# A change to a kernel

A Trainium2 kernel in Tile. Each change is traced through the code before it is run; then its result is given, and at the end why.

## The inputs

From the reference program:

~~~python
D_MODEL = 1024
BATCH = 1
SEQ = 256
DEPTH = 2
GRID_W = 64
CTX_LEN = 256
HEAD_DIM = D_MODEL // 16
FNET_GROUPS = 4
FNET_GROUP_DIM = D_MODEL // 8
FNET_WIDTH = FNET_GROUPS * FNET_GROUP_DIM
RET_HEADS = 4
RET_QK_DIM = HEAD_DIM
RET_V_DIM = 2 * HEAD_DIM
RET_CHUNK = 128
EVEN_SPLITS = (FNET_WIDTH,
               FNET_WIDTH + RET_HEADS * RET_QK_DIM,
               FNET_WIDTH + 2 * RET_HEADS * RET_QK_DIM,
               FNET_WIDTH + 2 * RET_HEADS * RET_QK_DIM + RET_HEADS * RET_V_DIM)
EVEN_IN_WIDTH = FNET_WIDTH + 2 * RET_HEADS * RET_QK_DIM + 2 * RET_HEADS * RET_V_DIM
EVEN_OUT_WIDTH = FNET_WIDTH + RET_HEADS * RET_V_DIM
DIFF_HEADS = 8
DIFF_V_DIM = 2 * HEAD_DIM
ODD_IN_WIDTH = 3 * DIFF_HEADS * 2 * HEAD_DIM
ODD_OUT_WIDTH = DIFF_HEADS * DIFF_V_DIM
Q_BLOCK = 128
ROPE_BASE = 10000.0
FFN_DIM = 256 * ((8 * D_MODEL // 3 + 255) // 256)
N_EXPERTS = 8
TOP_K = 2
EXPERT_DIM = 7 * D_MODEL // 2
N_MOD = 6
EPS = 1e-6
~~~

The reference program's inputs, by name, type and shape:

~~~text
x: float32 [1, 256, 1024]
c: float32 [1, 1024]
ctx: float32 [1, 256, 1024]
c_ctx: float32 [1024]
w_mod: float32 [2, 1024, 6144]
b_mod: float32 [2, 6144]
w_in_even: float32 [1, 1024, 2048]
w_out_even: float32 [1, 1024, 1024]
ret_decay_fwd: float32 [1, 4]
ret_decay_bwd: float32 [1, 4]
ffn_w1: float32 [1, 1024, 2816]
ffn_w3: float32 [1, 1024, 2816]
ffn_w2: float32 [1, 2816, 1024]
w_in_odd: float32 [1, 1024, 3072]
w_out_odd: float32 [1, 1024, 1024]
q_norm_gain: float32 [1, 64]
k_norm_gain: float32 [1, 64]
lambda_q1: float32 [1, 64]
lambda_k1: float32 [1, 64]
lambda_q2: float32 [1, 64]
lambda_k2: float32 [1, 64]
subln_gain: float32 [1, 128]
w_router: float32 [1, 1024, 8]
moe_w1: float32 [1, 8, 1024, 3584]
moe_w3: float32 [1, 8, 1024, 3584]
moe_w2: float32 [1, 8, 3584, 1024]
~~~

## The kernel

This version passes the check below. Parts that the changes do not touch are left out, as marked.

~~~python
import math
from collections import deque
from contextlib import ExitStack
import numpy as np
import concourse.bacc as bacc
import concourse.bass as bass
import concourse.tile as tile
from concourse import mybir
from concourse.bass_utils import run_bass_kernel_spmd
F32 = mybir.dt.float32
F32R = mybir.dt.float32r
U32 = mybir.dt.uint32
I32 = mybir.dt.int32
AF = mybir.ActivationFunctionType
ALU = mybir.AluOpType
AX = mybir.AxisListType
P = 128
D = 1024
KT = D // P
NC = 256
T = 512
FFN = 2816
NFT = FFN // P
EXP = 8
EDIM = 3584
NF = EDIM // 512
EPS = 1e-6
RAW, RAW0, RAWF, RAW2, RAW3, WS, WS2 = 4, 5, 6, 5, 2, 3, 1
LAM_INIT = 0.8 - 0.6 * float(np.exp(-0.3))
S_DEC, S_QG, S_QGS, S_KG, S_KGS, S_SUB, S_LAM, S_BMOD, S_C, S_WR = np.cumsum(
    [0, 8, 64, 64, 64, 64, 1, 4, 96, 16])
S_END = int(S_WR) + 64
C_ID, C_RC, C_RS, C_R, C_IO, C_TRI, C_END = np.cumsum([0, 128, 128, 128, 128, 128, 128])
def program(ctx, tc, a, out, upto=99, tap=None):
    nc = tc.nc
    V, S, G, TE = nc.vector, nc.scalar, nc.gpsimd, nc.tensor
    if tap is None:
        def tap(*_):
            pass
    def pool(name, bufs=1, **kw):
        return tc.tile_pool(name=name, bufs=bufs, **kw)
    ps = ctx.enter_context(pool("ps", 8, space=bass.MemoryType.PSUM))
    keep = ctx.enter_context(pool("keep"))
    rawp = ctx.enter_context(pool("raw", RAW))
    wsp = ctx.enter_context(pool("ws", WS))
    tmp = ctx.enter_context(pool("tmp", side="right"))
    early = ctx.enter_context(ExitStack())
    xs = [early.enter_context(pool("xc", side="right")).tile([P, KT, NC], F32, name="xc"),
          keep.tile([P, KT, NC], F32, name="xl")]
    def bank(name="ps"):
        return ps.tile([P, 512], F32, tag="ps", name=name)
    def t512(name):
        return tmp.tile([P, 512], F32, tag="t", name=name, bufs=6)
    def split(hi, lo, full, eng=None):
        S.copy(hi, full)
        (eng or V).tensor_tensor(lo, full, hi.bitcast(F32), op=ALU.subtract)
    def mm3(o, wh, wl, xh, xl, first, last, **kw):
        TE.matmul(o, wh, xh, start=first, stop=False, **kw)
        TE.matmul(o, wh, xl, start=False, stop=False, **kw)
        TE.matmul(o, wl, xh, start=False, stop=last, **kw)
    small = keep.tile([P, S_END], F32, name="small")
    nc.sync.dma_start(small, a["small"])
    const = keep.tile([P, C_END], F32, name="const")
    nc.scalar.dma_start(const, a["const"])
    for i in range(2):
        nc.scalar.dma_start(xs[i].rearrange("p k t -> p (k t)"), a["x"][i])
    ident = const[:, C_ID:C_ID + P]
    ones = keep.tile([P, P], F32, name="ones")
    V.memset(ones, 1.0)
    ring, pairs = [], [wsp] * WS
    def buffers(*pools):
        ring[:] = [p for p, n in pools for _ in range(n)]
    def load(src):
        p = ring.pop(0)
        ring.append(p)
        t = p.tile([P, 2048], F32, tag="raw", name="raw")
        nc.sync.dma_start(t, src)
        return t
    class Stream:
        def __init__(self, ahead):
            self.todo, self.ready, self.split_, self.ahead, self.eng = deque(), deque(), deque(), ahead, V
        def add(self, *srcs):
            self.todo.extend(srcs)
        def _more(self):
            t = load(self.todo.popleft())
            self.ready.extend((t, q) for q in range(2))
        def fetch(self, n=None):
            for _ in range(n or not self.ready):
                self._more()
        def prepare(self, n):
            while len(self.split_) < n and (self.ready or self.todo):
                self.fetch()
                t, q = self.ready.popleft()
                p = pairs.pop(0)
                pairs.append(p)
                hi = p.tile([P, 1024], F32R, tag="whi", name="whi")
                lo = p.tile([P, 1024], F32R, tag="wlo", name="wlo")
                split(hi, lo, t[:, 1024 * q:1024 * (q + 1)], self.eng)
                self.split_.append((hi, lo))
        def take(self, ahead=None):
            self.prepare(1 + (self.ahead if ahead is None else ahead))
            return self.split_.popleft()
    W = Stream(1)
    seq = [(e, f) for e in range(EXP) for f in range(NF)]
    def plan_experts():
        for i, at in enumerate(seq + [None]):
            srcs = [a[n][at] for n in ("moe_w1", "moe_w3") if at]
            if i:
                srcs.append(a["moe_w2"][seq[i - 1]])
            W.add(*(b[:, 2048 * h:2048 * (h + 1)] for b in srcs for h in range(2)))
    silu_c = keep.tile([P, KT, 32], F32, name="silu_c")
    V.memset(silu_c, 0.0)
    S.activation(silu_c[:, :, 0:2], small[:, S_C:S_C + 16].rearrange("p (k s) -> p k s", s=2), AF.Silu)
    mods = [keep.tile([P, 48, 2], F32, name=f"mods{l}") for l in range(2)]
    def adaln(l, chunks):
        last = None
        def done(c, row):
            pt = bank("pt")
            for b in range(4):
                TE.transpose(pt[:, P * b:P * (b + 1)], row[:, P * b:P * (b + 1)], ident)
            red = tmp.tile([P, 4, 2], F32, tag="red", name="red", bufs=2)
            V.tensor_reduce(red, pt.rearrange("p (b j s) -> p b s j", b=4, j=4)[:, :, 0:2, :],
                            axis=AX.X, op=ALU.add)
            m = mods[l][:, 4 * c:4 * c + 4, :]
            bm = small[:, S_BMOD + 48 * l + 4 * c:S_BMOD + 48 * l + 4 * c + 4]
            V.tensor_tensor(m, red, bm.unsqueeze(2).to_broadcast([P, 4, 2]), op=ALU.add)
            if c // 2 in (1, 4):
                V.tensor_scalar_add(m, m, 1.0)
        for c in chunks:
            pm = bank("pm")
            for half in range(2):
                w = load(a["w_mod"][l, c, half]).rearrange("p (k n) -> p k n", n=512)
                for j in range(4):
                    TE.matmul(pm[32 * j:32 * j + 32, :], silu_c[:, 4 * half + j, :], w[:, j, :],
                              start=half == 0, stop=half == 1)
                if half == 0:
                    if last:
                        done(*last)
                    yield
            row = t512("row")
            S.copy(row, pm)
            last = c, row
            yield
        done(*last)
        yield
    def run(steps, n=None):
        while n is None or n > 0:
            try:
                next(steps)
            except StopIteration:
                return
            if n is not None:
                n -= 1
    def mod(l, m, kt, s):
        return mods[l][:, 8 * m + kt, s:s + 1]
    def new_acc():
        return tmp.tile([P, T], F32, tag="acc", name="acc", bufs=1)
    def add_square(acc, kt, s, eng=V):
        c = slice(NC * s, NC * (s + 1))
        if kt == 0:
            S.activation(acc[:, c], xs[s][:, kt], AF.Square)
        else:
            sq = t512("sq")[:, :NC]
            S.activation(sq, xs[s][:, kt], AF.Square)
            eng.tensor_tensor(acc[:, c], acc[:, c], sq, op=ALU.add)
    def rsqrt(r, w, scale):
        h = tmp.tile([P, 8], F32, tag="rh", name="rh", bufs=2)[:, :w]
        g = tmp.tile([P, 8], F32, tag="rg", name="rg", bufs=2)[:, :w]
        V.tensor_scalar(h, r, scale, EPS, op0=ALU.mult, op1=ALU.add)
        yield
        V.tensor_scalar(r.bitcast(I32), h.bitcast(I32), -0.5, 1597463007.0, op0=ALU.mult, op1=ALU.add)
        yield
        for _ in range(3):
            V.tensor_mul(g, r, r)
            yield
            V.scalar_tensor_tensor(g, g, -0.5, h, op0=ALU.mult, op1=ALU.mult)
            yield
            V.scalar_tensor_tensor(r, g, 1.5, r, op0=ALU.add, op1=ALU.mult)
            yield
    class Rstd:
        def __init__(self, src, n, cols):
            self.m, self.n = cols // P, n
            self.pt = bank("pt")
            for i in range(self.m):
                TE.transpose(self.pt[:, P * i:P * (i + 1)], src[:, P * i:P * (i + 1)], ident)
        def root(self):
            m = self.m
            r = tmp.tile([P, 4], F32, tag="r4", name="r4", bufs=2)[:, :m]
            V.tensor_reduce(r, self.pt[:, :P * m].rearrange("p (m q) -> p m q", q=P), axis=AX.X, op=ALU.add)
            yield
            yield from rsqrt(r, m, 1.0 / self.n)
            self.r = r
        def chain(self):
            yield from self.root()
            m, r = self.m, self.r
            self.dg = t512("dg").rearrange("p (m q) -> p m q", q=P)[:, :m]
            V.tensor_tensor(self.dg, ident.unsqueeze(1).to_broadcast([P, m, P]),
                            r.unsqueeze(2).to_broadcast([P, m, P]), op=ALU.mult)
            yield
        def get(self):
            pr = bank("pr")[:, :P * self.m]
            TE.matmul(pr, ones, self.dg.rearrange("p m q -> p (m q)"), start=True, stop=True)
            return pr
    def rstd_of(src, n, cols):
        r = Rstd(src, n, cols)
        run(r.chain())
        yield
        yield r.get()
    def modulated(l, m, rstd, kts, kinds, hhi, hlo):
        for kt in kts:
            t = t512("nt")
            cs = [slice(NC * i, NC * (i + 1)) for i in range(len(kinds))]
            for c, s in zip(cs, kinds):
                V.scalar_tensor_tensor(t[:, c], xs[s][:, kt], mod(l, m + 1, kt, s), rstd[:, c],
                                       op0=ALU.mult, op1=ALU.mult)
                yield
            for c, s in zip(cs, kinds):
                shift = mod(l, m, kt, s)
                if kt % 2:
                    S.activation(t[:, c], t[:, c], AF.Identity, bias=shift)
                    S.copy(hhi[:, kt, c], t[:, c])
                    G.tensor_tensor(hlo[:, kt, c], t[:, c], hhi[:, kt, c].bitcast(F32), op=ALU.subtract)
                else:
                    S.activation(hhi[:, kt, c], t[:, c], AF.Identity, bias=shift)
                    V.scalar_tensor_tensor(hlo[:, kt, c], t[:, c], shift, hhi[:, kt, c].bitcast(F32),
                                           op0=ALU.add, op1=ALU.subtract)
                yield
    def together(a, b):
        for _ in a:
            next(b, None)
        run(b)
    def normed_by(acc, n, cols, filler, n1, n2):
        run(filler, n1)
        steps = rstd_of(acc, n, cols)
        next(steps)
        run(filler, n2)
        return next(steps)
    def half_norms(l, m, acc):
        steps = rstd_of(acc[:, :NC], D, NC)
        next(steps)
        hhi, hlo = yield
        rstd = next(steps)
        lat = Rstd(acc[:, NC:], D, NC)
        together(modulated(l, m, rstd, range(KT), (0,), hhi[:, :, :NC], hlo[:, :, :NC]), lat.chain())
        yield
        run(modulated(l, m, lat.get(), range(KT), (1,), hhi[:, :, NC:], hlo[:, :, NC:]))
        yield
    def residual(l, m, dt, po, acc, kinds=(0, 1), eng=V):
        for i, s in enumerate(kinds):
            V.scalar_tensor_tensor(xs[s][:, dt], po[:, NC * i:NC * (i + 1)], mod(l, m, dt, s), xs[s][:, dt],
                                   op0=ALU.mult, op1=ALU.add)
            if acc is not None:
                add_square(acc, dt, s, eng)
    def token_major(hhi, hlo, banks):
        banks.extend(bank("ptm") for _ in range(4))
        for q in range(4):
            wh, wl = W.take()
            for k2 in range(2):
                kt = 2 * q + k2
                c = slice(512 * k2, 512 * (k2 + 1))
                for tt, po in enumerate(banks):
                    tk = slice(P * tt, P * (tt + 1))
                    TE.matmul(po, hhi[:, kt, tk], wh[:, c], start=kt == 0, stop=False)
                    TE.matmul(po, hhi[:, kt, tk], wl[:, c], start=False, stop=False)
                    TE.matmul(po, hlo[:, kt, tk], wh[:, c], start=False, stop=kt == KT - 1)
                yield
    def transposed(po, w, hh, hl, off=0):
        wh, wl = w
        for kt in range(KT):
            c = slice(off + P * kt, off + P * (kt + 1))
            mm3(po, wh[:, c], wl[:, c], hh(kt), hl(kt), kt == 0, kt == KT - 1)
    W.add(*(a["w_in_even"][c, h] for c in (0, 1, 2) for h in range(2)))
    W.add(*(a["w_gate_even"][h] for h in range(2)))
    W.add(*(a["w_out_even"][h] for h in range(4)))
    raw0_st = ExitStack()
    raw0 = raw0_st.enter_context(pool("raw0", RAW0, reuse_waits="tile"))
    buffers((raw0, RAW0), (rawp, RAW))
    acc = new_acc()
    for s in range(2):
        for kt in range(KT):
            add_square(acc, kt, s)
    first = adaln(0, (0, 2))
    run(first, 3)
    steps = rstd_of(acc, D, T)
    next(steps)
    run(first)
    rstd = next(steps)
    W.fetch()
    second = adaln(0, (1, 3))
    ad0 = adaln(0, range(4, 12))
    act = early.enter_context(pool("act", side="right"))
    hhi = act.tile([P, KT, T], F32R, tag="hhi", name="hhi")
    hlo = act.tile([P, KT, T], F32R, tag="hlo", name="hlo")
    run(modulated(0, 0, rstd, range(4), (0, 1), hhi, hlo))
    fb, qb, vb = [], [], []
    fsteps = token_major(hhi, hlo, fb)
    run(fsteps, 2)
    run(second, 2)
    run(fsteps, 1)
    run(second)
    buffers((rawp, RAW))
    run(modulated(0, 0, rstd, range(4, 8), (0, 1), hhi, hlo))
    tap("h0_hi", hhi.bitcast(F32))
    tap("h0_lo", hlo.bitcast(F32))
    run(fsteps)
    raw0_st.close()
    with ExitStack() as st:
        mix = st.enter_context(pool("mix"))
        qz = {n: mix.tile([P, 4, T], F32R, name=f"qz{n}") for n in "hl"}
        for n in "hl":
            G.memset(qz[n].bitcast(F32), 0.0)
        kT = {n: mix.tile([P, 2, T], F32R, name=f"kT{n}") for n in "hl"}
        yf = mix.tile([P, 4, T], F32, name="yf")
        fch = mix.tile([P, 1280], F32R, tag="ath", name="fch")
        fcl = mix.tile([P, 1280], F32R, tag="atl", name="fcl")
        uh = mix.tile([P, 4, 512], F32R, tag="tok", name="uh", bufs=2)
        ul = mix.tile([P, 4, 512], F32R, tag="tok", name="ul", bufs=2)
        fc = load(a["four"])
        split(fch, fcl, fc[:, :1280])
        for tt, po in enumerate(fb):
# ... lines 321 to 323 left out
        def four_a(gr):
            ah = mix.tile([P, 2, T], F32R, tag="fah", name="fah")
            al = mix.tile([P, 2, T], F32R, tag="fal", name="fal")
            for s in range(2):
                pa = bank("pa")
                for t2 in range(2):
                    d = slice(P * gr, P * (gr + 1))
                    n = slice(512 * t2, 512 * (t2 + 1))
                    mm3(pa, uh[:, 2 * s + t2, d], ul[:, 2 * s + t2, d], fch[:, n], fcl[:, n], t2 == 0, t2 == 1)
                pv = pa.rearrange("p (c n) -> p c n", c=2)
                split(ah[:, :, NC * s:NC * (s + 1)], al[:, :, NC * s:NC * (s + 1)], pv)
            return ah, al
        def four_b(gr, ah, al):
            py = bank("py")
            for c in range(2):
                m = slice(1024 + P * c, 1024 + P * (c + 1))
                mm3(py, fch[:, m], fcl[:, m], ah[:, c], al[:, c], c == 0, c == 1)
            S.copy(yf[:, gr], py)
        qsteps = token_major(hhi, hlo, qb)
        run(qsteps, 2)
        run(ad0, 1)
        for gr in range(4):
            ab = four_a(gr)
            if gr < 3:
                run(qsteps, 2)
            run(ad0, 1 if gr < 3 else 2)
            four_b(gr, *ab)
        run(qsteps)
        tap("y0", yf)
        dec = small[:, S_DEC:S_DEC + 8]
        lg = mix.tile([P, 8], F32, name="lg")
        u = mix.tile([P, 8], F32, name="u")
        v2 = mix.tile([P, 8], F32, name="v2")
        w2 = mix.tile([P, 8], F32, name="w2")
        V.tensor_scalar_mul(u, dec, -1.0)
        V.tensor_tensor(u, u, dec, op=ALU.min)
# ... lines 360 to 371 left out
        masks = mix.tile([P, 4, 6, P], F32, name="masks")
        R = const[:, C_R:C_R + P]
        dist = mix.tile([P, 8, P], F32, tag="ath", name="dist")
# ... lines 375 to 380 left out
        for h in range(4):
            lf, lb = lg[:, h:h + 1], lg[:, 4 + h:5 + h]
            ex = mix.tile([P, 7, P], F32, tag="fah", name="ex")
# ... lines 384 to 399 left out
        tok = mix.tile([P, 4, 512], F32, tag="tok", name="qk", bufs=2)
        for tt, po in enumerate(qb):
            r = tok[:, tt]
            if tt < 2:
                S.copy(r, po)
                continue
            pv = po.rearrange("p (h d) -> p h d", d=64)
            rv = r.rearrange("p (h d) -> p h d", d=64)
            t = t512("rt")
            tv = t.rearrange("p (h d) -> p h d", d=64)
            V.tensor_tensor(rv, pv, rc[:, tt - 2].unsqueeze(1).to_broadcast([P, 8, 64]), op=ALU.mult)
            for hf in range(2):
                d, o = slice(32 * hf, 32 * hf + 32), slice(32 - 32 * hf, 64 - 32 * hf)
                V.tensor_tensor(tv[:, :, d], pv[:, :, o],
                                rs[:, tt - 2, d].unsqueeze(1).to_broadcast([P, 8, 32]), op=ALU.mult)
            G.tensor_add(r, r, t)
        def pair(i, pr):
            pt = bank("pt")
            c = slice(256 * i + P * pr, 256 * i + P * (pr + 1))
            for tt in range(4):
                TE.transpose(pt[:, P * tt:P * (tt + 1)], tok[:, tt, c], ident)
            if i == 1:
                S.mul(kT["h"][:, pr], pt, 0.125)
                V.scalar_tensor_tensor(kT["l"][:, pr], pt, 0.125, kT["h"][:, pr].bitcast(F32),
                                       op0=ALU.mult, op1=ALU.subtract)
            else:
                for j in range(2):
                    rows = slice(64 * j, 64 * j + 64)
                    split(qz["h"][rows, 2 * pr + j], qz["l"][rows, 2 * pr + j], pt[rows])
        vsteps = token_major(hhi, hlo, vb)
        run(vsteps, 2)
        run(ad0, 1)
        run(vsteps, 2)
        pair(0, 0)
        pair(1, 0)
        run(vsteps, 2)
        run(ad0, 1)
        pair(0, 1)
        pair(1, 1)
        run(vsteps)
        vh = mix.tile([P, 4, 512], F32R, tag="tok", name="vh", bufs=2)
        vl = mix.tile([P, 4, 512], F32R, tag="tok", name="vl", bufs=2)
        for tt, po in enumerate(vb):
            split(vh[:, tt], vl[:, tt], po)
        if upto <= 2:
            return
        oms = [mix.tile([P, 2, T], F32, tag=f"fa{n}", name=f"om{n}") for n in "hl"]
        spans = []
        for j in range(4):
            off = spans[-1][0].stop if spans else 0
            spans.append((slice(off, off + (T if j < 2 else NC)), 0 if j < 2 else NC))
        def scores(h):
            ah = mix.tile([P, 1536], F32R, tag="ath", name="ah")
            al = mix.tile([P, 1536], F32R, tag="atl", name="al")
            for j, (c, i0) in enumerate(spans):
# ... lines 455 to 461 left out
                if j % 2 == 0:
                    V.tensor_mul(t, pS, mk[:, P:P + n])
                else:
                    V.tensor_mul(t[:, :NC], pS[:, :NC], mk[:, :NC])
                    if n > NC:
# ... lines 467 to 470 left out
        def gate(h):
            pg = bank("pg")
            transposed(pg, W.take(), lambda k: hhi[:, k], lambda k: hlo[:, k])
            sg = t512("sg")
            S.activation(sg, pg, AF.Silu)
            return sg
        def mixed(h, ah, al, sg):
# ... lines 478 to 484 left out
            V.tensor_mul(om, po, sg)
            yield
            steps = rstd_of(sq, P, T)
            next(steps)
            yield
            V.tensor_mul(om, om, next(steps))
            yield
        last = iter(())
        for h in range(4):
            st_ = scores(h)
            run(last, 1)
            sg = gate(h)
            new = mixed(h, *st_, sg)
            run(new, 1)
            run(last)
            last = new
        mh = act.tile([P, KT, T], F32R, tag="hhi", name="mh")
        ml = act.tile([P, KT, T], F32R, tag="hlo", name="ml")
        for kt in range(4):
            split(mh[:, kt], ml[:, kt], yf[:, kt])
        run(ad0, 2)
        run(last, 1)
        run(ad0, 2)
        run(last)
        for kt in range(4, KT):
            split(mh[:, kt], ml[:, kt], oms[kt // 2 - 2][:, kt % 2])
# ... lines 511 to 514 left out
    sf = ctx.enter_context(ExitStack())
    rawf = sf.enter_context(pool("rawf", RAWF, reuse_waits="tile"))
    buffers((rawf, RAWF), (rawp, RAW))
    for g in range(2):
        W.add(a["ffn_13"][g])
# ... lines 520 to 531 left out
    for s in range(2):
        tk = slice(NC * s, NC * (s + 1))
        for i, w in enumerate(ws):
            po = bank("po")[:, :NC]
            transposed(po, w, lambda k: mh[:, k, tk], lambda k: ml[:, k, tk])
            residual(0, 2, KT - 2 + i, po, acc, (s,))
            if s == 1 and i == 0:
                norms = half_norms(0, 3, acc)
                run(norms, 1)
    tap("x0a0", xs[0])
    tap("x0a1", xs[1])
    if upto <= 4:
        return
    ad1 = adaln(1, range(0, 12))
    hhi = act.tile([P, KT, T], F32R, tag="hhi", name="hhi")
    hlo = act.tile([P, KT, T], F32R, tag="hlo", name="hlo")
    run(ad0)
    norms.send((hhi, hlo))
    acc = new_acc()
    fp = sf.enter_context(pool("ffn", 3))
    gg = []
    def ffn_hidden(ft):
        if ft >= NFT:
            return
        if ft % 2 == 0:
            gg.append(tuple(fp.tile([P, 2, T], F32R, tag=f"g{n}", name=f"g{n}") for n in "hl"))
        gh, gl = gg[-1]
        p1, p3 = bank("p1"), bank("p3")
        if ft == 0:
            ws = [W.take() for _ in range(2)]
            for s in range(2):
                tk = slice(NC * s, NC * (s + 1))
                for kt in range(KT):
                    for po, (wh, wl) in zip((p1, p3), ws):
                        c = slice(P * kt, P * (kt + 1))
                        mm3(po[:, tk], wh[:, c], wl[:, c], hhi[:, kt, tk], hlo[:, kt, tk], kt == 0, kt == KT - 1)
                run(norms, 1)
        else:
            for po in (p1, p3):
                transposed(po, W.take(), lambda k: hhi[:, k], lambda k: hlo[:, k])
        sl = t512("sl")
        S.activation(sl, p1, AF.Silu)
        V.tensor_mul(sl, sl, p3)
        split(gh[:, ft % 2], gl[:, ft % 2], sl)
    ffn_hidden(0)
    ffn_hidden(1)
    NG = NFT // 2
    for g in range(NG):
        ffn_hidden(2 * g + 2)
        gh, gl = gg[g]
        if g == NG - 3:
            buffers((rawp, RAW))
        if g == NG - 1:
            ws = [W.take() for _ in range(2)]
            for s in range(2):
                tk = slice(NC * s, NC * (s + 1))
                for dt in range(KT):
# ... lines 589 to 593 left out
                    residual(0, 5, dt, po, acc, (s,))
                    if s == 1 and dt == 3:
                        norms = half_norms(1, 0, acc)
                        run(norms, 1)
            break
        for dt in range(KT):
            if dt % 4 == 0:
                wh, wl = W.take()
            po = bank("po")
            for k in range(2):
                c = slice(256 * (dt % 4) + P * k, 256 * (dt % 4) + P * (k + 1))
                mm3(po, wh[:, c], wl[:, c], gh[:, k], gl[:, k], k == 0, k == 1)
            residual(0, 5, dt, po, None)
        if g > 0:
            run(ad1, 1)
        ffn_hidden(2 * g + 3)
    tap("x0b0", xs[0])
    tap("x0b1", xs[1])
    if upto <= 5:
        return
    sf.close()
    for g in range(4):
        W.add(*(a["w_in_odd"][i, g] for i in ((0, 1, 2) if g else (1, 0, 2))))
    W.add(*(a["w_out_odd"][g] for g in range(4)))
    hhi = act.tile([P, KT, T], F32R, tag="hhi", name="hhi")
    hlo = act.tile([P, KT, T], F32R, tag="hlo", name="hlo")
    run(ad1, 3)
    norms.send((hhi, hlo))
    with ExitStack() as st:
        at = st.enter_context(pool("att"))
        lp = at.tile([P, 2], F32, name="lp")
        for i in range(2):
            V.tensor_mul(lp[:, i:i + 1], small[:, S_LAM + 2 * i:S_LAM + 2 * i + 1],
                         small[:, S_LAM + 2 * i + 1:S_LAM + 2 * i + 2])
        pl = bank("pl")
        TE.matmul(pl[:, 0:2], ones, lp, start=True, stop=True)
        le = at.tile([P, 2], F32, name="le")
        S.activation(le, pl[:, 0:2], AF.Exp)
        lam = at.tile([P, 1], F32, name="lam")
# ... lines 633 to 635 left out
        sub = at.tile([P, 1], F32, name="sub")
        V.tensor_scalar_mul(sub, small[:, S_SUB:S_SUB + 1], 1.0 - LAM_INIT)
        tabs = {}
        for nm, o in (("q", S_QG), ("k", S_KG)):
            t = at.tile([P, 2, 2, 64], F32, name=f"tab_{nm}")
            for i, (cc, g0) in enumerate(((C_RC, o), (C_RS, o + 64))):
                V.tensor_tensor(t[:, i], const[:, cc:cc + P].rearrange("p (t d) -> p t d", t=2),
                                small[:, g0:g0 + 64].unsqueeze(1).to_broadcast([P, 2, 64]), op=ALU.mult)
            tabs[nm] = t
        qzs = [{n: at.tile([P, 2, 2, NC], F32R, name=f"qz{n}{i}") for n in "hl"} for i in range(2)]
# ... lines 646 to 648 left out
        oh = at.tile([P, KT, NC], F32R, name="oh")
        ol = at.tile([P, KT, NC], F32R, name="ol")
        def proj_halves(done):
            ws = [W.take() for _ in range(2)]
            for half in range(2):
                pb = bank("pp")
                for kt in range(KT):
                    wh, wl = ws[kt // 4]
                    c = slice(256 * (kt % 4), 256 * (kt % 4 + 1))
                    for i in range(2):
                        po = pb[:, 256 * i:256 * (i + 1)]
                        tk = slice(NC * half + P * i, NC * half + P * (i + 1))
                        kw = dict(skip_group_check=True)
                        TE.matmul(po, hhi[:, kt, tk], wh[:, c], start=kt == 0 and i == 0, stop=False, **kw)
                        TE.matmul(po, hhi[:, kt, tk], wl[:, c], start=False, stop=False, **kw)
                        TE.matmul(po, hlo[:, kt, tk], wh[:, c], start=False, stop=kt == KT - 1 and i == 1, **kw)
                if half == 0:
                    first = pb
                    yield
            done(0, first)
            done(1, pb)
            yield
        def proj(tiles, done):
            banks = [bank("pp") for _ in range(len(tiles) // 2)]
            for q in range(2):
                wh, wl = W.take()
                for k4 in range(4):
                    kt = 4 * q + k4
                    c = slice(256 * k4, 256 * (k4 + 1))
                    for i, tt in enumerate(tiles):
                        po = banks[i // 2][:, 256 * (i % 2):256 * (i % 2 + 1)]
                        tk = slice(P * tt, P * (tt + 1))
                        f, e = kt == 0 and i % 2 == 0, kt == KT - 1 and i % 2 == 1
                        kw = dict(skip_group_check=True)
                        TE.matmul(po, hhi[:, kt, tk], wh[:, c], start=f, stop=False, **kw)
                        TE.matmul(po, hhi[:, kt, tk], wl[:, c], start=False, stop=False, **kw)
                        TE.matmul(po, hlo[:, kt, tk], wh[:, c], start=False, stop=e, **kw)
                    if kt % 2:
                        yield
            for i, po in enumerate(banks):
                done(tiles[2 * i] // 2, po)
        def normed(nm, half, po):
            sq = t512("sq")
            S.activation(sq, po, AF.Square)
            ss = tmp.tile([P, 8], F32, tag="ss", name="ss", bufs=2)
# ... lines 694 to 715 left out
        def heads(r):
            pt = bank("pt")
            for h in range(2):
                for i in range(2):
                    TE.transpose(pt[:, P * (2 * h + i):P * (2 * h + i + 1)],
                                 r[:, 256 * i + P * h:256 * i + P * (h + 1)], ident)
            return pt.rearrange("p (h t) -> p h t", h=2)
        class Group:
            def __init__(self, g):
                self.kT = {n: at.tile([P, 2, T], F32R, tag=f"kT{n}", name=f"kT{n}", bufs=2) for n in "hl"}
                self.v = {n: at.tile([P, 4, 256], F32R, tag=f"v{n}", name=f"v{n}", bufs=2) for n in "hl"}
                self.qz = qzs[g % 2]
                self.r = {}
                self.q = proj(range(2, 4), lambda half, po: self.norm("q", half, po))
                norm_k = lambda half, po: self.norm("k", half, po)
                self.k = proj(range(4), norm_k) if g else proj_halves(norm_k)
                self.vs = proj(range(4), self.values)
            def norm(self, nm, half, po):
                self.r[nm, half] = normed(nm, half, po)
            def values(self, half, po):
                pv = po.rearrange("p (t c) -> p t c", t=2)
                split(self.v["h"][:, 2 * half:2 * half + 2], self.v["l"][:, 2 * half:2 * half + 2], pv)
            def keys(self, half):
                pt = heads(self.r["k", half])
                tk = slice(NC * half, NC * (half + 1))
                split(self.kT["h"][:, :, tk], self.kT["l"][:, :, tk], pt)
            def queries(self):
                pt = heads(self.r["q", 1])
                for m in range(2):
                    rows = slice(64 * m, 64 * m + 64)
                    hi = self.qz["h"][rows, :, m]
                    S.mul(hi, pt[rows], 0.125)
                    V.scalar_tensor_tensor(self.qz["l"][rows, :, m], pt[rows], 0.125, hi.bitcast(F32),
                                           op0=ALU.mult, op1=ALU.subtract)
        class Attend:
            def __init__(self, g, grp):
                self.g, self.grp, self.probs = g, grp, {}
                self.aT = [None, None]
                self.po = None
            def scores(self, h, qt):
                es, rs_ = [], []
                qz, kT = self.grp.qz, self.grp.kT
                for m in range(2):
# ... lines 759 to 761 left out
                    mx = tmp.tile([P, 1], F32, tag="mx", name="mx", bufs=4)
                    V.tensor_reduce(mx, pS, axis=AX.X, op=ALU.max, negate=True)
                    ex = t512("ex")
                    sm = tmp.tile([P, 1], F32, tag="sm", name="sm", bufs=4)
# ... lines 766 to 773 left out
            def turn(self, h, qt):
                if qt == 0:
                    self.aT[h] = {n: at.tile([P, 4, NC], F32R, tag=f"aT{n}", name=f"aT{n}", bufs=2) for n in "hl"}
                pt = bank("pt")
                for kt in range(4):
                    TE.transpose(pt[:, P * kt:P * (kt + 1)], self.probs[h, qt][:, P * kt:P * (kt + 1)], ident)
                qs = slice(P * qt, P * (qt + 1))
                split(self.aT[h]["h"][:, :, qs], self.aT[h]["l"][:, :, qs], pt.rearrange("p (k q) -> p k q", k=4))
            def mix(self, h):
                if h == 0:
                    self.po = bank("po")
                e = slice(P * h, P * (h + 1))
                v, aT = self.grp.v, self.aT[h]
                for kt in range(4):
                    mm3(self.po[:, NC * h:NC * (h + 1)], v["h"][:, kt, e], v["l"][:, kt, e],
                        aT["h"][:, kt], aT["l"][:, kt], kt == 0, kt == 3)
# ... lines 790 to 868 left out
        early.close()
        raw2 = ctx.enter_context(pool("raw2", RAW2, side="right", reuse_waits="tile"))
        W.fetch(len(W.todo))
        buffers((raw2, RAW2), (rawp, RAW))
# ... lines 873 to 882 left out
        cst = keep.tile([P, EXP], F32, name="cst")
# ... lines 884 to 914 left out
        def part(j, dt):
            wh, wl = ws[dt // 4]
            c = slice(512 * j + P * (dt % 4), 512 * j + P * (dt % 4 + 1))
            po = pos[dt // 2][:, NC * (dt % 2):NC * (dt % 2 + 1)]
            f, e = j == 0 and dt % 2 == 0, j == 1 and dt % 2 == 1
            kw = dict(skip_group_check=True)
            TE.matmul(po, wh[:, c], oh[:, 6 + j], start=f, stop=False, **kw)
            TE.matmul(po, wh[:, c], ol[:, 6 + j], start=False, stop=False, **kw)
            TE.matmul(po, wl[:, c], oh[:, 6 + j], start=False, stop=e, **kw)
        def sums(dt):
            if dt % 4 == 0:
                for tt in range(2):
                    xT[tt, dt // 4] = bank("xT")
            for tt in range(2):
                x_ = xs[1][:, dt, P * tt:P * (tt + 1)]
                TE.matmul(pl[:, 8 * tt:8 * (tt + 1)], x_, wr[:, dt], start=dt == tt == 0, stop=dt == KT - 1 and tt == 1,
                          skip_group_check=True)
                TE.transpose(xT[tt, dt // 4][:, P * (dt % 4):P * (dt % 4 + 1)], x_, ident)
# ... lines 933 to 950 left out
        for tt in range(2):
# ... lines 952 to 962 left out
    W.ahead = WS + WS2 - 1
    mo = ctx.enter_context(pool("moe"))
    rstd = mo.tile([P, 2], F32, name="rstd")
    V.tensor_copy(rstd, pss[:, 0:2])
    run(rsqrt(rstd, 2, 1.0 / D))
    lg2 = mo.tile([P, 2, EXP], F32, name="lg2")
    for tt in range(2):
# ... lines 970 to 973 left out
    m8 = mo.tile([P, 2, 8], F32, name="m8")
    ix = mo.tile([P, 2, 8], U32, name="ix")
    fx = mo.tile([P, 2, 8], F32, name="fx")
    for tt in range(2):
# ... lines 978 to 980 left out
    ohs = [mo.tile([P, 2, EXP], F32, name=f"oh{i}") for i in range(2)]
    sel = mo.tile([P, 2, EXP], F32, name="sel")
# ... lines 983 to 992 left out
    rk = mo.tile([P, 2, EXP], F32, name="rk")
    V.scalar_tensor_tensor(rk, pk[:, 0:16].rearrange("p (t e) -> p t e", t=2), 1.0, sel, op0=ALU.add, op1=ALU.mult)
    V.tensor_scalar_add(rk, rk, -1.0)
    def one_hots(dst, base, experts):
        for e in experts:
            for tt in range(2):
                if base:
                    V.tensor_scalar(dst[:, tt, e], io, float(base), rk[:, tt, e:e + 1],
                                    op0=ALU.add, op1=ALU.is_equal)
                else:
                    V.tensor_scalar(dst[:, tt, e], io, rk[:, tt, e:e + 1], None, op0=ALU.is_equal)
    hot = mo.tile([P, 2, EXP, P], F32R, name="hot")
    one_hots(hot, 0, range(2))
    tm = {n: mo.tile([P, 2, D], F32R, name=f"tm{n}") for n in "hl"}
    for b in range(2):
        for tt in range(2):
# ... lines 1009 to 1013 left out
    comb = mo.tile([P, 2, EXP], F32, name="comb")
    most_i = mo.tile([P, 1], I32, name="most_i")
    def gates():
        one_hots(hot, 0, range(2, EXP))
        g2 = mo.tile([P, 2, 2], F32, name="g2")
# ... lines 1019 to 1023 left out
        for tt in range(2):
# ... lines 1025 to 1028 left out
        for tt in range(2):
            TE.matmul(pc[:, 0:8], ones, sel[:, tt], start=tt == 0, stop=tt == 1)
        mc = mo.tile([P, 1], F32, name="mc")
        V.tensor_reduce(mc, pc[:, 0:8], axis=AX.X, op=ALU.max)
        V.tensor_copy(most_i, mc)
    pT = mo.tile([P, 2, NC], F32R, name="pT")
    gs = mo.tile([P, EXP], F32, name="gs")
    def slots_back(p2):
        pt = bank("pt")
        for i in range(4):
            e, tt = 2 * p2 + i // 2, i % 2
            TE.transpose(pt[:, P * i:P * (i + 1)], hot[:, tt, e].bitcast(F32), ident)
        S.copy(pT, pt.rearrange("p (e t) -> p e t", e=2))
        pg = bank("pg")
        for e in range(2):
            for tt in range(2):
                TE.matmul(pg[:, e:e + 1], hot[:, tt, 2 * p2 + e].bitcast(F32), comb[:, tt, 2 * p2 + e:2 * p2 + e + 1],
                          start=tt == 0, stop=tt == 1)
        V.tensor_copy(gs[:, 2 * p2:2 * p2 + 2], pg[:, 0:2])
    ep = ctx.enter_context(pool("exp"))
    def gather(p2, eng=G):
        res = {n: ep.tile([P, KT, 2 * P], F32R, tag=f"x{n}", name=f"x{n}") for n in "hl"}
# ... lines 1051 to 1068 left out
    def experts(x0, then=None):
        xg, py, gTs = {}, {}, {}
        def hidden(po, e):
            c = slice(P * (e % 2), P * (e % 2 + 1))
            xh, xl = xg[e // 2]["h"], xg[e // 2]["l"]
            for q in range(4):
                wh, wl = W.take()
                for k2 in range(2):
                    kt = 2 * q + k2
                    w = slice(512 * k2, 512 * (k2 + 1))
                    TE.matmul(po, xh[:, kt, c], wh[:, w], start=kt == 0, stop=False)
                    TE.matmul(po, xh[:, kt, c], wl[:, w], start=False, stop=False)
                    TE.matmul(po, xl[:, kt, c], wh[:, w], start=False, stop=kt == KT - 1)
        def turn(i, sl):
            pt = bank("pt")
            for k in range(4):
                TE.transpose(pt[:, P * k:P * (k + 1)], sl[:, P * k:P * (k + 1)], ident)
            gT = {n: ep.tile([P, 4, P], F32R, tag=f"g{n}", name=f"g{n}") for n in "hl"}
            split(gT["h"], gT["l"], pt.rearrange("p (k s) -> p k s", k=4))
            gTs[i] = gT
# ... lines 1089 to 1101 left out
        def rows(e):
            yh = ep.tile([P, D], F32R, tag="yh", name="yh")
            yl = ep.tile([P, D], F32R, tag="yl", name="yl")
            for n in range(2):
                c = slice(512 * n, 512 * (n + 1))
                S.mul(yh[:, c], py[e][n], gs[:, e:e + 1])
                V.scalar_tensor_tensor(yl[:, c], py[e][n], gs[:, e:e + 1], yh[:, c].bitcast(F32),
                                       op0=ALU.mult, op1=ALU.subtract)
            return yh, yl
        def scatter(e, yh, yl):
            for dt in range(KT):
                po = bank("po")[:, :NC]
                c = slice(P * dt, P * (dt + 1))
                TE.matmul(po, yh[:, c], pT[:, e % 2], start=True, stop=False)
                TE.matmul(po, yl[:, c], pT[:, e % 2], start=False, stop=True)
                residual(1, 5, dt, po, None, (1,))
# ... lines 1118 to 1140 left out
        turn(len(seq) - 1, prev)
        finish(len(seq) - 1)
        scatter(EXP - 1, *rows(EXP - 1))
    experts(gather(0, V), gates)
    most = nc.values_load(most_i[0:1, 0:1], min_val=0, max_val=NC)
    with tc.If(most > P):
        one_hots(hot, P, range(EXP))
        plan_experts()
        experts(gather(0))
    nc.sync.dma_start(out, xs[1].rearrange("p k t -> p (k t)"))
def constants():
    c = np.zeros((P, C_END), np.float32)
    c[:, C_ID:C_ID + P] = np.eye(P)
    tok = np.arange(256)
    inv = 10000.0 ** (-np.arange(16) / 16)
    ang = np.concatenate([(tok // 64)[:, None] * inv, (tok % 64)[:, None] * inv], 1)
    cos, sin = np.cos(ang), np.sin(ang)
    rc = np.concatenate([cos, cos], 1).reshape(2, P, 64)
    rs = np.concatenate([-sin, sin], 1).reshape(2, P, 64)
    c[:, C_RC:C_RC + P] = rc.transpose(1, 0, 2).reshape(P, P)
    c[:, C_RS:C_RS + P] = rs.transpose(1, 0, 2).reshape(P, P)
    i = np.arange(P)
    c[:, C_R:C_R + P] = i[None, :] - i[:, None]
    c[:, C_IO:C_IO + P] = i[None, :]
    c[:, C_TRI:C_TRI + P] = i[:, None] < i[None, :]
    f = np.zeros((P, 2048), np.float32)
    n = np.arange(256)
    th = 2 * np.pi * ((n[:, None] * n[None, :]) % 256) / 256
    cs = np.concatenate([np.cos(th), np.sin(th)], 1).reshape(2, P, 512)
    f[:, :1024] = cs.transpose(1, 0, 2).reshape(P, 1024)
    th = 2 * np.pi * ((i[:, None] * i[None, :]) % P) / P
    sc = 1.0 / math.sqrt(256 * 128)
    f[:, 1024:1152] = sc * np.cos(th)
    f[:, 1152:1280] = -sc * np.sin(th)
    return c, f
def lay_out(inputs):
    g = {k: np.asarray(v) for k, v in inputs.items()}
    def cont(v):
        return np.ascontiguousarray(v)
    def kmajor(w, halves=2):
        n = w.shape[1] // 512
        k = KT // halves
        return cont(w.reshape(halves, k, P, n, 512).transpose(3, 0, 2, 1, 4)).reshape(n, halves, P, k * 512)
    def cmajor(w):
        n = w.shape[1] // 256
        return cont(w.reshape(KT, P, n, 2, P).transpose(2, 1, 3, 0, 4)).reshape(n, P, 2048)
    m = {}
    xa = np.concatenate([g["ctx"][0], g["x"][0]], 0)
    m["x"] = cont(xa.reshape(2, NC, KT, P).transpose(0, 3, 2, 1)).reshape(2, P, KT * NC)
    s = np.zeros((P, S_END), np.float32)
    s[:, S_DEC:S_DEC + 4] = g["ret_decay_fwd"][0]
    s[:, S_DEC + 4:S_DEC + 8] = g["ret_decay_bwd"][0]
# ... lines 1193 to 1196 left out
    s[:, S_SUB] = g["subln_gain"][0]
    for j, n in enumerate(("lambda_q1", "lambda_k1", "lambda_q2", "lambda_k2")):
        s[:64, S_LAM + j] = g[n][0]
    s[:, S_BMOD:S_BMOD + 96] = g["b_mod"].reshape(2, 48, P).transpose(2, 0, 1).reshape(P, 96)
    cc = np.stack([g["c_ctx"], g["c"][0]], 1)
    s[:, S_C:S_C + 16] = cc.reshape(KT, P, 2).transpose(1, 0, 2).reshape(P, 16)
    s[:, S_WR:S_WR + 64] = g["w_router"][0].reshape(KT, P, EXP).transpose(1, 0, 2).reshape(P, 64)
    m["small"] = s
    m["const"], m["four"] = constants()
    m["w_mod"] = np.stack([kmajor(g["w_mod"][l]) for l in range(2)])
    m["w_in_even"] = kmajor(g["w_in_even"][0][:, :1536])
    m["w_gate_even"] = cmajor(g["w_in_even"][0][:, 1536:])
    m["w_out_even"] = cmajor(g["w_out_even"][0])
    w13 = [g[n][0].reshape(KT, P, NFT, P).transpose(2, 1, 0, 3).reshape(NFT, P, 1, D) for n in ("ffn_w1", "ffn_w3")]
    m["ffn_13"] = np.concatenate(w13, 2).reshape(NFT, P, 2 * D)
    m["ffn_2"] = cont(g["ffn_w2"][0].reshape(FFN // 256, 2, P, KT, P).transpose(0, 2, 3, 1, 4)).reshape(-1, P, 2048)
    m["w_in_odd"] = cont(g["w_in_odd"][0].reshape(KT, P, 3, 4, 256).transpose(2, 3, 1, 0, 4)).reshape(3, 4, P, 2048)
    m["w_out_odd"] = cont(g["w_out_odd"][0].reshape(4, 2, P, 2, 512).transpose(0, 2, 3, 1, 4)).reshape(4, P, 2048)
    for n in ("moe_w1", "moe_w3"):
        m[n] = cont(g[n][0].reshape(EXP, KT, P, NF, 512).transpose(0, 3, 2, 1, 4)).reshape(EXP, NF, P, 4096)
    m["moe_w2"] = cont(g["moe_w2"][0].reshape(EXP, NF, 4, P, D).transpose(0, 1, 3, 2, 4)).reshape(EXP, NF, P, 4096)
    return m
def kernel(**inputs):
    arrays = lay_out(inputs)
    nc = bacc.Bacc("TRN2", target_bir_lowering=False, num_devices=1)
    a = {n: nc.dram_tensor(n, v.shape, F32, kind="ExternalInput").ap() for n, v in arrays.items()}
    out = nc.dram_tensor("out", (P, KT * NC), F32, kind="ExternalOutput").ap()
    with tile.TileContext(nc) as tc, ExitStack() as ctx:
        program(ctx, tc, a, out)
    r = run_bass_kernel_spmd(nc, [arrays], core_ids=[0])
    y = np.asarray(r.results[0]["out"]).reshape(P, KT, NC)
    return np.ascontiguousarray(y.transpose(2, 1, 0)).reshape(1, NC, D)
~~~

## The check

Each version is built for the chip and then run in the instruction-level simulator with its race detector on. The run must end, and the outputs must be finite and agree with the reference within bounds. A version can fail by a data race, a semaphore race, a deadlock, NaN or inf, wrong values, a read of memory that it has not written, or a refusal by the build. The simulator fills memory that was never written with NaN and refuses most reads of bytes that still belong to an earlier tile. Tile gives a tile its slot at its first write; tiles of one tag take their slots in the order in which the code first writes them, while other ready work may be reordered; a deadlock over slots is found when the kernel is built. The race detector takes semaphore waits and drains, with what follows from them, as order. Queue order serves between TensorE's matmuls and transposes, except in the row-tile case below; on another engine it does not order a compute instruction's write after an earlier compute instruction's read, whatever the distance. It also counts as data races, when nothing orders them, two engines on one PSUM bank and 32-partition quadrant, reads included; two matmuls from different row tiles of one tiling mode into one bank and quadrant; and two Pool instructions in which different Q7 cores both read or both write the same 16 partitions, the cores being counted from each operand's start partition. A wait on an engine's compute instruction covers its earlier compute instructions. Most reads of SBUF or PSUM bytes last written under another tensor's name are refused, padding included.

## Change 1, to the kernel above

~~~diff
--- before.py
+++ after.py
@@ -25,7 +25,7 @@
 EDIM = 3584
 NF = EDIM // 512
 EPS = 1e-6
-RAW, RAW0, RAWF, RAW2, RAW3, WS, WS2 = 4, 5, 6, 5, 2, 3, 1
+RAW, RAW0, RAWF, RAW2, RAW3, WS, WS2 = 4, 6, 6, 5, 2, 3, 1
 LAM_INIT = 0.8 - 0.6 * float(np.exp(-0.3))
 S_DEC, S_QG, S_QGS, S_KG, S_KGS, S_SUB, S_LAM, S_BMOD, S_C, S_WR = np.cumsum(
     [0, 8, 64, 64, 64, 64, 1, 4, 96, 16])
@@ -60,10 +60,10 @@
         TE.matmul(o, wl, xh, start=False, stop=last, **kw)
     small = keep.tile([P, S_END], F32, name="small")
     nc.sync.dma_start(small, a["small"])
+    nc.sync.dma_start(xs[0].rearrange("p k t -> p (k t)"), a["x"][0])
     const = keep.tile([P, C_END], F32, name="const")
     nc.scalar.dma_start(const, a["const"])
-    for i in range(2):
-        nc.scalar.dma_start(xs[i].rearrange("p k t -> p (k t)"), a["x"][i])
+    nc.scalar.dma_start(xs[1].rearrange("p k t -> p (k t)"), a["x"][1])
     ident = const[:, C_ID:C_ID + P]
     ones = keep.tile([P, P], F32, name="ones")
     V.memset(ones, 1.0)
@@ -112,37 +112,41 @@
     V.memset(silu_c, 0.0)
     S.activation(silu_c[:, :, 0:2], small[:, S_C:S_C + 16].rearrange("p (k s) -> p k s", s=2), AF.Silu)
     mods = [keep.tile([P, 48, 2], F32, name=f"mods{l}") for l in range(2)]
-    def adaln(l, chunks):
-        last = None
+    for l in range(2):
+        for m in (1, 4):
+            b = small[:, S_BMOD + 48 * l + 8 * m:S_BMOD + 48 * l + 8 * (m + 1)]
+            V.tensor_scalar_add(b, b, 1.0)
+    def adaln(l, blocks, ahead=0):
+        loaded, todo = deque(), deque(c for c in blocks if c is not None)
         def done(c, row):
             pt = bank("pt")
-            for b in range(4):
+            for b in range(2):
                 TE.transpose(pt[:, P * b:P * (b + 1)], row[:, P * b:P * (b + 1)], ident)
-            red = tmp.tile([P, 4, 2], F32, tag="red", name="red", bufs=2)
-            V.tensor_reduce(red, pt.rearrange("p (b j s) -> p b s j", b=4, j=4)[:, :, 0:2, :],
+            red = tmp.tile([P, 2, 2], F32, tag="red", name="red", bufs=2)
+            V.tensor_reduce(red, pt[:, :256].rearrange("p (b j s) -> p b s j", b=2, j=4)[:, :, 0:2, :],
                             axis=AX.X, op=ALU.add)
-            m = mods[l][:, 4 * c:4 * c + 4, :]
-            bm = small[:, S_BMOD + 48 * l + 4 * c:S_BMOD + 48 * l + 4 * c + 4]
-            V.tensor_tensor(m, red, bm.unsqueeze(2).to_broadcast([P, 4, 2]), op=ALU.add)
-            if c // 2 in (1, 4):
-                V.tensor_scalar_add(m, m, 1.0)
-        for c in chunks:
+            bm = small[:, S_BMOD + 48 * l + 2 * c:S_BMOD + 48 * l + 2 * c + 2]
+            V.tensor_tensor(mods[l][:, 2 * c:2 * c + 2, :], red, bm.unsqueeze(2).to_broadcast([P, 2, 2]), op=ALU.add)
+        last = None
+        for c in blocks:
+            if c is None:
+                done(*last)
+                last = None
+                yield
+                continue
+            while todo and len(loaded) <= ahead:
+                loaded.append(load(a["w_mod"][l, todo.popleft()]))
+            w = loaded.popleft().rearrange("p (k n) -> p k n", n=256)
             pm = bank("pm")
-            for half in range(2):
-                w = load(a["w_mod"][l, c, half]).rearrange("p (k n) -> p k n", n=512)
-                for j in range(4):
-                    TE.matmul(pm[32 * j:32 * j + 32, :], silu_c[:, 4 * half + j, :], w[:, j, :],
-                              start=half == 0, stop=half == 1)
-                if half == 0:
-                    if last:
-                        done(*last)
-                    yield
+            for k in range(KT):
+                j = k % 4
+                TE.matmul(pm[32 * j:32 * j + 32, :256], silu_c[:, k, :], w[:, k, :], start=k < 4, stop=k >= 4)
+            if last:
+                done(*last)
             row = t512("row")
-            S.copy(row, pm)
+            S.copy(row[:, :256], pm[:, :256])
             last = c, row
             yield
-        done(*last)
-        yield
     def run(steps, n=None):
         while n is None or n > 0:
             try:
@@ -263,7 +267,8 @@
                     TE.matmul(po, hhi[:, kt, tk], wh[:, c], start=kt == 0, stop=False)
                     TE.matmul(po, hhi[:, kt, tk], wl[:, c], start=False, stop=False)
                     TE.matmul(po, hlo[:, kt, tk], wh[:, c], start=False, stop=kt == KT - 1)
-                yield
+                    if tt % 2:
+                        yield
     def transposed(po, w, hh, hl, off=0):
         wh, wl = w
         for kt in range(KT):
@@ -279,27 +284,29 @@
     for s in range(2):
         for kt in range(KT):
             add_square(acc, kt, s)
-    first = adaln(0, (0, 2))
-    run(first, 3)
+    first = adaln(0, (0, 4, None))
+    run(first, 2)
     steps = rstd_of(acc, D, T)
     next(steps)
     run(first)
     rstd = next(steps)
     W.fetch()
-    second = adaln(0, (1, 3))
-    ad0 = adaln(0, range(4, 12))
+    second = adaln(0, (1, 5, None, 2, 6, None, 3, 7, None), 2)
+    ad0 = adaln(0, [*range(8, 24), None])
     act = early.enter_context(pool("act", side="right"))
     hhi = act.tile([P, KT, T], F32R, tag="hhi", name="hhi")
     hlo = act.tile([P, KT, T], F32R, tag="hlo", name="hlo")
-    run(modulated(0, 0, rstd, range(4), (0, 1), hhi, hlo))
     fb, qb, vb = [], [], []
     fsteps = token_major(hhi, hlo, fb)
-    run(fsteps, 2)
-    run(second, 2)
-    run(fsteps, 1)
-    run(second)
+    for k2 in range(4):
+        run(modulated(0, 0, rstd, range(2 * k2, 2 * k2 + 2), (0, 1), hhi, hlo))
+        if k2 < 3:
+            run(fsteps, 2)
+            run(second, 2)
+            run(fsteps, 1)
+            run(second, 1)
+            run(fsteps, 1)
     buffers((rawp, RAW))
-    run(modulated(0, 0, rstd, range(4, 8), (0, 1), hhi, hlo))
     tap("h0_hi", hhi.bitcast(F32))
     tap("h0_lo", hlo.bitcast(F32))
     run(fsteps)
@@ -340,12 +347,12 @@
                 mm3(py, fch[:, m], fcl[:, m], ah[:, c], al[:, c], c == 0, c == 1)
             S.copy(yf[:, gr], py)
         qsteps = token_major(hhi, hlo, qb)
-        run(qsteps, 2)
+        run(qsteps, 4)
         run(ad0, 1)
         for gr in range(4):
             ab = four_a(gr)
             if gr < 3:
-                run(qsteps, 2)
+                run(qsteps, 4)
             run(ad0, 1 if gr < 3 else 2)
             four_b(gr, *ab)
         run(qsteps)
@@ -427,12 +434,12 @@
                     rows = slice(64 * j, 64 * j + 64)
                     split(qz["h"][rows, 2 * pr + j], qz["l"][rows, 2 * pr + j], pt[rows])
         vsteps = token_major(hhi, hlo, vb)
-        run(vsteps, 2)
+        run(vsteps, 4)
         run(ad0, 1)
-        run(vsteps, 2)
+        run(vsteps, 4)
         pair(0, 0)
         pair(1, 0)
-        run(vsteps, 2)
+        run(vsteps, 4)
         run(ad0, 1)
         pair(0, 1)
         pair(1, 1)
@@ -542,11 +549,12 @@
     tap("x0a1", xs[1])
     if upto <= 4:
         return
-    ad1 = adaln(1, range(0, 12))
+    ad1 = adaln(1, [*range(24), None])
     hhi = act.tile([P, KT, T], F32R, tag="hhi", name="hhi")
     hlo = act.tile([P, KT, T], F32R, tag="hlo", name="hlo")
+    run(ad0, 2)
+    norms.send((hhi, hlo))
     run(ad0)
-    norms.send((hhi, hlo))
     acc = new_acc()
     fp = sf.enter_context(pool("ffn", 3))
     gg = []
@@ -604,8 +612,7 @@
                 c = slice(256 * (dt % 4) + P * k, 256 * (dt % 4) + P * (k + 1))
                 mm3(po, wh[:, c], wl[:, c], gh[:, k], gl[:, k], k == 0, k == 1)
             residual(0, 5, dt, po, None)
-        if g > 0:
-            run(ad1, 1)
+        run(ad1, 1)
         ffn_hidden(2 * g + 3)
     tap("x0b0", xs[0])
     tap("x0b1", xs[1])
@@ -617,8 +624,9 @@
     W.add(*(a["w_out_odd"][g] for g in range(4)))
     hhi = act.tile([P, KT, T], F32R, tag="hhi", name="hhi")
     hlo = act.tile([P, KT, T], F32R, tag="hlo", name="hlo")
-    run(ad1, 3)
+    run(ad1, 1)
     norms.send((hhi, hlo))
+    run(ad1, 1)
     with ExitStack() as st:
         at = st.enter_context(pool("att"))
         lp = at.tile([P, 2], F32, name="lp")
@@ -1203,7 +1211,7 @@
     s[:, S_WR:S_WR + 64] = g["w_router"][0].reshape(KT, P, EXP).transpose(1, 0, 2).reshape(P, 64)
     m["small"] = s
     m["const"], m["four"] = constants()
-    m["w_mod"] = np.stack([kmajor(g["w_mod"][l]) for l in range(2)])
+    m["w_mod"] = cont(g["w_mod"].reshape(2, KT, P, 24, 256).transpose(0, 3, 2, 1, 4)).reshape(2, 24, P, 2048)
     m["w_in_even"] = kmajor(g["w_in_even"][0][:, :1536])
     m["w_gate_even"] = cmajor(g["w_in_even"][0][:, 1536:])
     m["w_out_even"] = cmajor(g["w_out_even"][0])
~~~

### Trace

1. Hunks in order.
 - `RAW0` goes from 5 to 6: one more 8 KiB slot in pool `raw0`.
 - The DMA of `xs[0]` moves to the sync queue; `xs[1]` stays on scalar.
 - `small` gets an in-place +1 on four 8-column bias ranges, and `adaln` is rewritten: 256-column blocks, `None` as a flush, `ahead` loads; it touches `pm`, `pt`, `row`, `red`, `mods`.
 - `token_major` yields twice per `kt`.
 - The opening is re-interleaved: `first`, `second`, `ad0`, `modulated` by pairs of `kt`.
 - `qsteps` and `vsteps` run counts double.
 - `ad1` takes 24 blocks; `norms.send` comes before the last `run(ad0)`.
 - `ad1` also runs at `g == 0`, and `run(ad1, 3)` becomes 1, send, 1.
 - `w_mod` is laid out as (2, 24, P, 2048).

2. Layout of `w_mod`. `reshape(2, KT, P, 24, 256).transpose(0, 3, 2, 1, 4)` gives [l, c, p, k, n], and 24·256 = 6144 is six mods of 1024. `load(a["w_mod"][l, c])` is [P, 2048], seen as `"p (k n) -> p k n"` with n=256. So `w[:, k]` is row block k, which meets `silu_c[:, k, :]`. Contraction and stationary operand agree.

3. Does the matmul group stay legal in PSUM? k=0..3 go with `start=k < 4` to quadrants 0..3, and k=4..7 add to the same quadrants with `stop`. The Trainium skill's PSUM page says a start clears the written bits only of the quadrants it writes, so the start of quadrant 1 leaves quadrant 0's sums alone. K is 128 throughout, hence there is one row tile and four column tiles; the row-tile conflict does not arise. All of `pm[:, :256]` is written before `S.copy(row[:, :256], pm[:, :256])`. The unused halves of `row` and `pt` are not read: the transposes take b=0,1 and the reduction takes `pt[:, :256]`.

4. Reduction indices. 256 columns split as b=2, j=4, s=32; `[:, :, 0:2, :]` gives [P,2,2,4], summed over j into [P,2,2]. It lands in `mods[l][:, 2*c:2*c+2, :]`. Block c covers mod c//4, kt 2(c%4) and the next one. The bias slice starts at `48*l + 2*c`, which matches.

5. The +1. The ranges are `S_BMOD + 48*l + 8*m` for m = 1, 4, disjoint from `S_C`, `S_WR` and `S_LAM`. The old test `c // 2 in (1, 4)` chose the same mods. The DMA of `small` writes these bytes first, the Vector add rewrites them under the same tensor name, and Tile orders the later `bm` reads. The values differ by rounding only. The loop names `l`, `m`, `b` at program level shadow nothing: the printed closures that use them take them as parameters or locals.

6. The opening by hand. `first` is (0, 4, None): `run(first, 2)` loads and multiplies block 0, then block 4 with `done(0)`; the later `run(first)` does `done(4)`. So kt 0,1 of shift and scale exist before `modulated(range(0, 2))`.
 - k2=0: the two steps of `run(fsteps, 2)` run kt=0, banks 0,1 and then 2,3. `second` does block 1, then block 5 with `done(1)`; the single run does the `None`, `done(5)`. Kt=1 is finished around it.
 - k2=1: `modulated(2, 3)` needs blocks 1 and 5, both done. Then blocks 2, 6 and the flush.
 - k2=2: kt 4,5 need blocks 2 and 6, done; then 3, 7 and the flush.
 - k2=3: kt 6,7 need 3 and 7, done. `run(fsteps)` takes the last 4 of 16 yields.
 No `hhi[:, kt]` is read before its write in the code.

7. Do the loads ahead jam the ring, or outlive `raw0_st.close()`? The ring is six `raw0` then four `rawp`. Load 1 is block 0, 2 block 4, 3 weight tile 0 (`W.fetch()`). The first step of `second` has `len(loaded) <= 2`, so it loads 1, 5, 2 as loads 4 to 6, which fills `raw0` exactly. Load 7 is block 6 (`rawp`), load 8 weight tile 1, load 9 block 3, load 10 block 7. After `buffers((rawp, RAW))`, load 11 is weight tile 2, into the `rawp` slot of block 6, consumed at k2=1. The `raw0` tiles 0, 4, weight 0, 1, 5, 2 have all been read before the close. No load waits on a read that the code places later.

8. PSUM banks in the opening: `fb` holds 4, `pr` 1 until kt=7, leaving 3. A step of `second` holds the new `pm`, the `pt` of `done`, and perhaps the previous `pm` until its copy: 8 at most, and the previous copy depends on none of the later ones. Banks 2,3 of `fb` are first written before `run(second, 2)`, in code order. No cycle.

9. Space while `raw0` is open: `keep` about 15 KiB, `rawp` 32, `wsp` 24, `xc` 8, `tmp` about 15, `act` 32, `raw0` 48. About 174 KiB against roughly 208 usable; `mix` opens after the close. Room remains.

10. Yield counts of `ad0`. Old: 8 chunks with two yields and a last one, 17. New: 16 blocks and `None`, 17. Mod 2 ends with block 11, done at yield 5; six yields precede the retention heads. Printed runs before the send: 1+1+1+1+2, 1+1, 2+2, then 2, making 14. `norms.send` runs `modulated(0, 3, ...)`, which needs blocks 12..19; `done(19)` is at yield 13. That is met by one yield. Hidden lines can only add more. `run(ad0)` finishes mod 5 before any `residual(0, 5, ...)`.

11. Yield counts of `ad1`. g=0..9 give 10, then 1, so 11 before the send. `modulated(1, 0, ...)` needs blocks 0..7, and `done(7)` is at yield 9. After the send the total is 12, as before (9+3). For later mods, old mod m was done at yield 4m+5; new `done(4m+3)` is at yield 4m+5. The left-out runs in attention thus find the same mods ready, with the same number of loads.

12. Does moving a load to g=0 leave a `rawf` tile unread at `sf.close()`? The ring turns to `rawp` only at g == 8, as before. Each `adaln` load with `ahead=0` is consumed in the same step, so none of its tiles is pending at the close.

13. Slots of tag "t" (6). The new `row` stays held in every gap, where the old one was held in every second gap. Does that exhaust six? In the opening `last` is None after each flush. At the send, `dg` and one `row` stay while `nt` tiles pass through; in the FFN loop one `row` and `sl`. In attention `ex`, `sq` and the probabilities share the tag, and those lines are partly left out, so the peak cannot be formed. The old row was already held through the retention heads (yield 8) and in alternate gaps. In exchange, `pm` is no longer held across a yield, which eases the banks.

14. Run counts 4 for `qsteps` and `vsteps` equal the old 2, as each `kt` now yields twice. The x DMA on sync writes the same bytes of `xs[0]`, and Tile orders the squares after it.

15. Weighing: no certain fault was found. The riskiest new access is `norms.send` ahead of the last `run(ad0)`, closed by `run(ad0, 2)`, which brings block 19's `done` in at yield 13 of at least 14. The remaining doubt is the "t" slots in attention, where a deadlock would appear at build. The forecast is a pass.

Verdict before the run: it passes the check (chance of passing: 84 in 100).

### Result

The version passed the check.

## Why change 1 passed

A near version read memory that it had not written, or went out of bounds:

~~~text
RuntimeError: Attempt to read data for sbuf tensor mods0_86 (id: 12) accessed memory that's uninitialized
~~~

From that version to this one:

~~~diff
--- before.py
+++ after.py
@@ -118,5 +118,5 @@
             V.tensor_scalar_add(b, b, 1.0)
     def adaln(l, blocks, ahead=0):
-        loaded, todo = deque(), deque(blocks)
+        loaded, todo = deque(), deque(c for c in blocks if c is not None)
         def done(c, row):
             pt = bank("pt")
@@ -130,4 +130,9 @@
         last = None
         for c in blocks:
+            if c is None:
+                done(*last)
+                last = None
+                yield
+                continue
             while todo and len(loaded) <= ahead:
                 loaded.append(load(a["w_mod"][l, todo.popleft()]))
@@ -143,6 +148,4 @@
             last = c, row
             yield
-        done(*last)
-        yield
     def run(steps, n=None):
         while n is None or n > 0:
@@ -282,5 +285,5 @@
         for kt in range(KT):
             add_square(acc, kt, s)
-    first = adaln(0, (0, 4))
+    first = adaln(0, (0, 4, None))
     run(first, 2)
     steps = rstd_of(acc, D, T)
@@ -289,6 +292,6 @@
     rstd = next(steps)
     W.fetch()
-    second = adaln(0, (1, 5, 2, 6, 3, 7), 2)
-    ad0 = adaln(0, range(8, 24))
+    second = adaln(0, (1, 5, None, 2, 6, None, 3, 7, None), 2)
+    ad0 = adaln(0, [*range(8, 24), None])
     act = early.enter_context(pool("act", side="right"))
     hhi = act.tile([P, KT, T], F32R, tag="hhi", name="hhi")
@@ -302,8 +305,5 @@
             run(second, 2)
             run(fsteps, 1)
-            if k2 == 2:
-                run(second)
-            else:
-                run(second, 0)
+            run(second, 1)
             run(fsteps, 1)
     buffers((rawp, RAW))
@@ -550,5 +550,5 @@
     if upto <= 4:
         return
-    ad1 = adaln(1, range(24))
+    ad1 = adaln(1, [*range(24), None])
     hhi = act.tile([P, KT, T], F32R, tag="hhi", name="hhi")
     hlo = act.tile([P, KT, T], F32R, tag="hlo", name="hlo")
~~~

The tightest place is the opening: `modulated(0, 0, rstd, range(2 * k2, 2 * k2 + 2), (0, 1), hhi, hlo)` needs shift block k2 and scale block 4 + k2 in `mods[0]`. Inside `adaln`, a block's `done` runs only one step later, after the next block's matmuls.

In the near version `second` was `(1, 5, 2, 6, 3, 7)`. At k2=0, `run(second, 2)` took block 1, then block 5 with `done(1)`, and `run(second, 0)` advanced nothing. `done(5)` was due only in block 2's step, so at k2=1 `modulated` read scale columns 10 and 11 unwritten. The message names `mods0_86` as uninitialized; block 5 as the first missing one is the likely reading, since no column is printed.

Here `None` follows each pair, and `done(*last)` under `if c is None:` runs in the step taken by `run(second, 1)`. Thus `done(5)`, `done(6)` and `done(7)` come in code before `modulated` for k2=1, 2 and 3. `last = None` keeps the next block from repeating the flush.

The deciding rule is the refusal of a read of never-written memory, shown by the message; the missing write follows from the code. Tile orders only accesses that the code makes, and cannot supply a write that comes later.

On a chip. No chip run of this version is shown, and a pass in the simulator leaves that open.

The trace in hindsight. The forecast was right. Step 6 decided it: it ran each trip and placed `done(5)`, then the flushes after blocks 6 and 7, before the `modulated` that reads them. Step 10 is false in "six yields precede the retention heads": the head loop with `gate(h)` comes after 1+1+1+1+2 and 1+1, which is eight, as step 13 says. Its total of 14 before the send holds. Step 13 could not form the peak of tag "t" in attention, as lines are left out; the pass settles that no slot deadlock arose at build. Step 15 named the send as riskiest, though the near version broke in the opening that step 6 had closed.

To carry over. When a generator finishes each item one step late and its caller advances it by counts, list for every consumer the step in which its last item is finished, not the step in which that item is computed.
